# A change to a kernel

A Trainium2 kernel in raw Bass. Each change is traced through the code before it is run; then its result is given, and at the end why.

## The inputs

From the reference program:

~~~python
D_MODEL = 1024
BATCH = 1
SEQ = 1024
DEPTH = 4
N_MIXERS = 3
BLOCK_Q = 128
EPS = 1e-6
GLA_HEADS = 4
GLA_KEY_DIM = D_MODEL // 2
GLA_VAL_DIM = D_MODEL
GLA_DK = GLA_KEY_DIM // GLA_HEADS
GLA_DV = GLA_VAL_DIM // GLA_HEADS
GLA_GATE_RANK = 16
GLA_GATE_NORMALIZER = 16.0
GLA_CHUNK = 64
GLA_IN = 2 * GLA_KEY_DIM + 2 * GLA_VAL_DIM + GLA_GATE_RANK
MLA_HEADS = 16
MLA_Q_RANK = 256
MLA_KV_RANK = 128
MLA_NOPE = 128
MLA_ROPE = 64
MLA_V = 128
MLA_WIDTH = MLA_HEADS * MLA_V
MLA_IN = MLA_Q_RANK + MLA_KV_RANK + MLA_ROPE + MLA_WIDTH
ROPE_THETA = 10000.0
SB_HEADS = 16
SB_HEAD_DIM = 64
SB_WIDTH = SB_HEADS * SB_HEAD_DIM
SB_IN = 4 * SB_WIDTH
N_GLA_LAYERS = (DEPTH + 2) // 3
N_MLA_LAYERS = (DEPTH + 1) // 3
N_SB_LAYERS = DEPTH // 3
kernel_name = "interleaved_gla_mla_stickbreaking_trunk"
_drawn_inputs = setup_inputs
def setup_inputs(seed: int = 0) -> dict:
    key = jax.random.key(seed)
    ks = jax.random.split(key, 20)
    def w(k, shape, fan_in):
        return jax.random.normal(k, shape, jnp.float32) * (fan_in ** -0.5)
    def gain(k, shape):
        return 1.0 + 0.01 * jax.random.normal(k, shape, jnp.float32)
    nA, nB, nC = N_GLA_LAYERS, N_MLA_LAYERS, N_SB_LAYERS
    return {
        "x": jax.random.normal(ks[0], (BATCH, SEQ, D_MODEL), jnp.float32),
        "norm_g": gain(ks[1], (DEPTH, D_MODEL)),
        "final_g": gain(ks[2], (D_MODEL,)),
        "gla_w_in": w(ks[3], (nA, D_MODEL, GLA_IN), D_MODEL),
        "gla_w_gate2": w(ks[4], (nA, GLA_GATE_RANK, GLA_KEY_DIM), GLA_GATE_RANK),
        "gla_b_gate": 0.1 * jax.random.normal(ks[5], (nA, GLA_KEY_DIM), jnp.float32),
        "gla_norm_g": gain(ks[6], (nA, GLA_DV)),
        "gla_w_out": w(ks[7], (nA, GLA_VAL_DIM, D_MODEL), GLA_VAL_DIM),
        "mla_w_in": w(ks[8], (nB, D_MODEL, MLA_IN), D_MODEL),
        "mla_q_norm_g": gain(ks[9], (nB, MLA_Q_RANK)),
        "mla_kv_norm_g": gain(ks[10], (nB, MLA_KV_RANK)),
        "mla_w_uq": w(ks[11], (nB, MLA_Q_RANK, MLA_HEADS * (MLA_NOPE + MLA_ROPE)), MLA_Q_RANK),
        "mla_w_ukv": w(ks[12], (nB, MLA_KV_RANK, MLA_HEADS * (MLA_NOPE + MLA_V)), MLA_KV_RANK),
        "mla_w_out": w(ks[13], (nB, MLA_WIDTH, D_MODEL), MLA_WIDTH),
        "sb_w_in": w(ks[14], (nC, D_MODEL, SB_IN), D_MODEL),
        "sb_w_out": w(ks[15], (nC, SB_WIDTH, D_MODEL), SB_WIDTH),
    }
def setup_inputs(seed=0):
    import zlib
    import numpy as np
    out = dict(_drawn_inputs(seed))
    spreads = {}
    factors = {'norm_g': 2.99,
     'final_g': 5.568,
     'gla_norm_g': 6.571,
     'mla_q_norm_g': 8.0,
     'mla_kv_norm_g': 8.0}
    for name, (base, spread) in spreads.items():
        noise = np.random.default_rng([zlib.crc32(name.encode()), seed]).standard_normal(out[name].shape)
        drawn = base * np.exp(spread * noise) if base else spread * noise
        out[name] = __import__('jax').numpy.asarray(drawn.astype(out[name].dtype))
    for name, factor in factors.items():
        out[name] = (out[name] * factor).astype(out[name].dtype)
    return out
~~~

## The kernel

This version passes the check below. Parts that the changes do not touch are left out, as marked.

~~~python
from contextlib import ExitStack
import concourse.bass as bass
from concourse import mybir
from concourse.alu_op_type import AluOpType as ALU
ACT = mybir.ActivationFunctionType
F32 = mybir.dt.float32
F16 = mybir.dt.float16
AX_X = mybir.AxisListType.X
P = 128
D = 1024
KD = D // P
T = 1024
HALF = 512
TT = T // P
EPS = 1e-6
W_SCALE = 64.0
INV_W = 1.0 / W_SCALE
EXP_LN_TABLE = 6
GLA_HEADS, GLA_DK, GLA_DV, GLA_RANK = 4, 128, 256, 16
GLA_NORMALIZER = 16.0
GLA_SUB = 32
MLA_HEADS, MLA_NOPE, MLA_ROPE, MLA_V = 16, 128, 64, 128
# ... lines 23 to 38 left out
class Layer:
    NLOAD, NSPLIT = 2, 2
    PARTS = 4
    def __init__(self, nc, ctx, tag, net):
        self.nc, self.ctx, self.tag, self.net = nc, ctx, tag, net
        self.sems = []
        self.slabs = []
        self.units = []
# ... lines 47 to 58 left out
    def sem(self, name):
        s = self.ctx.enter_context(self.nc.semaphore(f"{self.tag}_{name}"))
        self.sems.append(s)
        return s
    def sb(self, name, shape, dt):
        return self.ctx.enter_context(self.nc.sbuf_tensor(f"{self.tag}_{name}", shape, dt))
    def slab(self, dram, cols, kinds, banks):
        s = len(self.slabs)
        self.slabs.append((dram, cols))
        out = [("w", s)]
        for kind, payload in kinds:
            n = len(self.units)
            b = banks[n % len(banks)]
            self.turn.append(1 + sum(u[3] == b for u in self.units))
            self.units.append((kind, payload, s, b))
            out.append(("u", n))
        self.last_unit_of[s] = len(self.units)
        return out
    def cut(self, items, names):
        out = []
        for it in items:
# ... lines 80 to 84 left out
    def open_early(self, items, units):
        out, rest, done = [], [], 0
        for it in items:
            early = it[0] != "u" and done < units
            (out if early else rest).append(it)
            done += it[0] == "part" and it[2] == self.PARTS - 2
        return out, rest
    def share(self, n, part, count):
        if n not in self.is_cut:
            return range(count)
        return range(count * part // self.PARTS, count * (part + 1) // self.PARTS)
    def finish_items(self, items):
# ... lines 97 to 107 stand in the diff
            if it[0] != "w":
                out.append(it)
        self.items = out
    def load_slab(self, sp, s):
        if s >= len(self.slabs):
            return
        dram, cols = self.slabs[s]
# ... lines 115 to 117 left out
        sp.dma_start(self.wf[s % self.NLOAD][:, 0:cols], dram).then_inc(self.w_loaded[s % self.NLOAD], 16)
# ... lines 119 to 124 left out
    def act_w(self, act, s):
        cols = self.slabs[s][1]
        act.wait_ge(self.w_loaded[s % self.NLOAD], 16 * (s // self.NLOAD + 1))
        if s >= self.NSPLIT:
            act.wait_ge(self.acc_ready, self.last_unit_of[s - self.NSPLIT])
            act.wait_ge(self.w_lo_done, s - self.NSPLIT + 1)
        act.activation(self.w_hi[s % self.NSPLIT][:, 0:cols], self.wf[s % self.NLOAD][:, 0:cols],
                       ACT.Copy, scale=W_SCALE).then_inc(self.w_hi_done, 1)
    def dve_w(self, dve, s):
        cols = self.slabs[s][1]
        dve.wait_ge(self.w_hi_done, s + 1)
        dve.scalar_tensor_tensor(out=self.w_lo[s % self.NSPLIT][:, 0:cols],
                                 in0=self.wf[s % self.NLOAD][:, 0:cols], scalar=W_SCALE,
                                 in1=self.w_hi[s % self.NSPLIT][:, 0:cols],
                                 op0=ALU.mult, op1=ALU.subtract).then_inc(self.w_lo_done, 1)
    def wait_unit(self, eng, n):
        eng.wait_ge(self.acc_free[self.units[n][3]], self.turn[n])
    def bank(self, b):
        return self.net.psum[:, b, :]
    def pe_begin_unit(self, pe, n, part):
        kind, payload, s, b = self.units[n]
# ... lines 146 to 150 left out
    def pe_feature_major(self, pe, n, part, act_hi, act_lo, blocks, half, width=P, col=0, stride=P):
# ... lines 152 to 155 left out
        last = len(blocks) - 1
        for i in self.share(n, part, len(blocks)):
# ... lines 158 to 161 left out
            mm = pe.matmul(out, wl[:, w], act_hi[:, k, tok], start=False, stop=(i == last))
            if i == last:
                mm.then_inc(self.acc_ready, 1)
    def pe_token_major(self, pe, n, part, act_hi, act_lo, blocks, half, col=0, stride=P):
        _, _, s, b = self.units[n]
        wh, wl = self.w_hi[s % self.NSPLIT], self.w_lo[s % self.NSPLIT]
        last = len(blocks) - 1
        for t in self.share(n, part, 4):
            tok = slice((4 * half + t) * P, (4 * half + t + 1) * P)
            out = self.bank(b)[:, t * P:(t + 1) * P]
            for i, k in enumerate(blocks):
# ... lines 173 to 175 left out
                mm = pe.matmul(out, act_lo[:, k, tok], wh[:, w], start=False, stop=(i == last))
# ... lines 177 to 180 left out
        L = self.layer = layer
# ... lines 182 to 188 left out
    def act(self, act, n, out):
        L, i = self.layer, self.order.index(n)
        b = self.buf[i % 2][:]
        act.wait_ge(L.acc_ready, n + 1)
        act.activation(out, L.bank(L.units[n][3]), ACT.Copy, scale=INV_W).then_inc(L.acc_free[L.units[n][3]], 1)
        act.wait_ge(self.clamped, i + 1)
        act.activation(b, b, ACT.Exp, scale=-1.0).then_inc(self.exp1, 1)
        act.wait_ge(self.exp1, i + 1)
        act.activation(b, b, ACT.Ln, bias=1.0).then_inc(self.ln, 1)
        act.wait_ge(self.ln, i + 1)
        act.activation(b, b, ACT.Exp, scale=-1.0).then_inc(self.sig, 1)
# ... lines 200 to 209 left out
    def wait_done(self, eng, n):
        eng.wait_ge(self.done, self.order.index(n) + 1)
# ... lines 212 to 215 left out
    def act(self, act, i, total, scale, eps, r):
        act.activation(r, total, ACT.Ln, scale=scale, bias=eps).then_inc(self.ln, 1)
        act.wait_ge(self.ln, i + 1)
        act.activation(r, r, ACT.Exp, scale=-0.5).then_inc(self.guess, 1)
    def dve_newton(self, dve, i, total, scale, m, r):
        dve.wait_ge(self.guess, i + 1)
        dve.scalar_tensor_tensor(out=m, in0=total, scalar=EPS / scale, in1=r, op0=ALU.add,
                                 op1=ALU.mult).then_inc(self.step, 1)
        dve.wait_ge(self.step, 3 * i + 1)
        dve.scalar_tensor_tensor(out=m, in0=m, scalar=-0.5 * scale, in1=r, op0=ALU.mult,
                                 op1=ALU.mult).then_inc(self.step, 1)
        dve.wait_ge(self.step, 3 * i + 2)
        dve.scalar_tensor_tensor(out=r, in0=m, scalar=1.5, in1=r, op0=ALU.add,
                                 op1=ALU.mult).then_inc(self.step, 1)
    def wait_done(self, eng, i):
        eng.wait_ge(self.step, 3 * i + 3)
class Norm:
    def __init__(self, layer, gain, m, r, xr):
        L = self.layer = layer
# ... lines 235 to 245 left out
    def act(self, act):
        L = self.layer
        for c in range(2):
            act.wait_ge(self.total, c + 1)
            self.rsqrt.act(act, c, L.bank(6 + c), 1.0 / D, L.net.eps[:], self.r[:, self.half(c)])
        for c in range(2):
            for k in range(KD):
                i = c * KD + k
                act.wait_ge(self.xr_ready[k % 2], i // 2 + 1)
                act.activation(L.net.h_hi[:, k, self.half(c)], self.xr[k % 4], ACT.Copy,
                               scale=self.gain[:, k:k + 1]).then_inc(self.hi_ready, 1)
    def make_xr(self, eng, c, k):
# ... lines 258 to 261 left out
        eng.tensor_tensor(self.xr[k % 4], self.layer.net.xT[:, k, self.half(c)],
                          self.r[:, self.half(c)], ALU.mult).then_inc(self.xr_ready[k % 2], 1)
# ... lines 264 to 268 left out
        L = self.layer
# ... lines 270 to 278 left out
    def lo(self, dve, c, k):
        dve.wait_ge(self.hi_ready, c * KD + k + 1)
        dve.scalar_tensor_tensor(out=self.layer.net.h_lo[:, k, self.half(c)], in0=self.xr[k % 4],
                                 scalar=self.gain[:, k:k + 1], in1=self.layer.net.h_hi[:, k, self.half(c)],
                                 op0=ALU.mult, op1=ALU.subtract).then_inc(self.lo_ready, 1)
    def wait_h(self, eng, c):
        eng.wait_ge(self.lo_ready, KD * (c + 1))
class Residual:
    def __init__(self, layer, sq):
        L = self.layer = layer
        self.sq = sq
        self.sq_ready, self.sum_ready = L.sem("sq_ready"), L.sem("sum_ready")
    def dve(self, dve, n):
        L = self.layer
# ... lines 293 to 295 left out
        dve.scalar_tensor_tensor(out=x, in0=L.bank(b), scalar=INV_W, in1=x, op0=ALU.mult,
                                 op1=ALU.add).then_inc(L.acc_free[b], 1)
    def act(self, act, n):
        L = self.layer
        _, (k, c, final, *_), _, b = L.units[n]
# ... lines 301 to 324 stand in the diff
        self.hi_ready = layer.sem("split_hi")
        self.order = []
    def number(self, n):
        self.order.append(n)
    def act(self, act, n, hi, scale, src=None):
        L = self.layer
        act.wait_ge(L.acc_ready, n + 1)
        act.activation(hi, L.bank(L.units[n][3]) if src is None else src, ACT.Copy,
                       scale=scale).then_inc(self.hi_ready, 1)
    def dve(self, dve, n, hi, lo, scale, src=None):
        L = self.layer
        b = L.units[n][3]
        dve.wait_ge(self.hi_ready, self.order.index(n) + 1)
        dve.scalar_tensor_tensor(out=lo, in0=L.bank(b) if src is None else src, scalar=scale, in1=hi,
                                 op0=ALU.mult, op1=ALU.subtract).then_inc(L.acc_free[b], 1)
# ... lines 340 to 361 left out
def clear_semaphores(nc, sems):
    numbers = sorted(s.num for s in sems)
    first = 0
    for i in range(1, len(numbers) + 1):
        if i == len(numbers) or numbers[i] != numbers[i - 1] + 1:
            nc.gpsimd.sem_clear(range(numbers[first], numbers[i - 1] + 1))
            first = i
    nc.all_engine_barrier()
class StickBreaking:
# ... lines 371 to 377 left out
        self.nc, self.net = nc, net
# ... lines 379 to 381 left out
            self.y_hi, self.y_lo = sb("y_hi", [P, KD, T], F16), sb("y_lo", [P, KD, T], F16)
# ... lines 383 to 419 left out
            self.yt_ready = sem("yt_ready")
            self.yh_ready = sem("yh_ready")
            self.yl_ready = sem("yl_ready")
# ... lines 423 to 428 left out
        L, out, later = self.L, [], []
# ... lines 430 to 464 left out
    def build_items(self, w_in, w_out):
        L = self.L
        filler = L.cut(self.projections(0, w_in), ("q", "k", "v", "g"))
        first_gate = next(i for i, it in enumerate(filler) if it[0] == "part" and L.units[it[1]][0] == "g") - 1
        items = [("start",)] + filler[:first_gate] + [("z", 0), ("lh", 0), ("ll", 0), ("z", 1)]
        filler = filler[first_gate:]
        main = []
        for p in range(self.PAIRS):
            for i, step in enumerate(self.attention(p)):
                if i == self.SHIFT:
                    items += weave(main, filler, lambda it: it[0] in ("u", "part"))
                    filler = L.cut(self.projections(p + 1, w_in), ("q", "k", "v", "g")) if p + 1 < self.PAIRS else []
# ... lines 477 to 484 stand in the diff
        L.finish_items(items)
    def where(self, s):
# ... lines 487 to 493 left out
    def pe(self, pe, kind, *a):
        L, net = self.L, self.net
# ... lines 496 to 498 left out
        elif kind in ("u", "part"):
            n, part = (*a, L.PARTS - 1)[:2]
            name, payload, _, _ = L.units[n]
            L.pe_begin_unit(pe, n, part)
            if name == "x":
                k, c, _ = payload
                pe.wait_ge(self.yl_ready, 2 * (L.share(n, part, KD)[-1] + 1))
# ... lines 506 to 514 left out
        elif kind == "z":
# ... lines 516 to 520 left out
            for h in range(2):
# ... lines 522 to 527 left out
                mm = pe.matmul(out, k, self.q_ll[:, p % 2, h, q], start=False, stop=True)
            mm.then_inc(self.z_ready, 1)
        elif kind == "t":
            s, = a
            _, first, _, _, _, off = self.where(s)
# ... lines 533 to 535 left out
            for h in range(2):
# ... lines 537 to 539 left out
                mm = pe.matmul(out, self.from_here[:], self.Ll[s % 2][:, h, off:HALF], start=False, stop=True,
                               skip_group_check=True)
            mm.then_inc(self.s_ready, 1)
        elif kind == "c":
            s, = a
            _, _, last, _, _, off = self.where(s)
# ... lines 546 to 553 left out
        elif kind == "pv":
            s, = a
            p, first, last, _, j, off = self.where(s)
# ... lines 557 to 572 left out
        L, net = self.L, self.net
# ... lines 574 to 635 left out
        L, net = self.L, self.net
# ... lines 637 to 707 left out
        L = self.L
# ... lines 709 to 741 left out
        L = self.L
# ... lines 743 to 762 left out
class LatentAttention:
    GROUP = 4
    ROPE_X = MLA_ROPE // 2
# ... lines 766 to 769 left out
        self.nc, self.net, self.w = nc, net, w
# ... lines 771 to 774 left out
            self.y_hi, self.y_lo = sb("y_hi", [P, 2 * self.GROUP, T], F16), sb("y_lo", [P, 2 * self.GROUP, T], F16)
# ... lines 776 to 814 left out
            self.yh_ready, self.yl_ready = sem("yh_ready"), sem("yl_ready")
# ... lines 816 to 819 left out
    ACC = [5, 6, 7]
# ... lines 821 to 825 left out
    def add_slab(self, dram, cols, units):
        L, out, later = self.L, [], []
        for it in L.slab(dram, cols, units, self.ACC):
# ... lines 829 to 834 left out
            name, payload, _, _ = L.units[n]
# ... lines 836 to 842 left out
            elif name in ("qr", "kr"):
                self.ropes.append((name[0], *payload))
# ... lines 845 to 847 left out
    def head_items(self, h):
# ... lines 849 to 851 left out
        for it in self.add_slab(self.w["up"][h], 512, [(n, (h, c)) for n in ("qn", "kn", "v") for c in range(2)]):
            out.append(it)
# ... lines 854 to 863 stand in the diff
        L = self.L
        latent = [self.add_slab(self.w["latent"][b], 1024, [("c", (b, c)) for c in range(2)]) for b in range(3)]
# ... lines 866 to 870 left out
        at = next(i for i, it in enumerate(ahead) if it[0] == "u") + 1
        items += ahead[:at] + [("rope", 0), ("rope", 1)] + ahead[at:] + self.head_items(0)
        last = MLA_HEADS * TT - 1
        items += [("s", 0), ("m", 0)]
        main, filler = [], []
        for t in range(last + 1):
            h, i = divmod(t, TT)
            if i == 0:
                if h + 1 < MLA_HEADS:
                    filler += self.head_items(h + 1)
                if h >= self.GROUP:
                    filler += self.out_items(h // self.GROUP - 1, h % self.GROUP)
                if 1 <= h < MLA_HEADS - 1:
                    filler += self.gate_items(h + 1)
            if i == TT - 1:
                items += weave(main, L.cut(filler, ("x", "g")), self.pe_cost)
                main, filler = [], []
            main += [("s", t + 1)] if t < last else []
            main += [("d", t)]
            main += [("m", t + 1)] if t < last else []
            main += [("t", t), ("e", t), ("gap", 1)]
# ... lines 892 to 899 stand in the diff
    def place_gates(self, items):
        out, taken, open_, units, done = [], [], [], 0, -1
        for item in items:
            if item[0] == "gz":
                taken.append((item[1], TT * (self.L.units[item[1]][1][0] - 1) - 1))
            elif item[0] != "g2":
                out.append(item)
# ... lines 907 to 924 left out
    def pe(self, pe, kind, *a):
        L, net = self.L, self.net
# ... lines 927 to 929 left out
        elif kind in ("u", "part"):
            n, part = (*a, L.PARTS - 1)[:2]
            name, payload, _, _ = L.units[n]
            L.pe_begin_unit(pe, n, part)
            c = payload[1]
            if name == "x":
                group = payload[3]
# ... lines 937 to 952 left out
        elif kind == "sums":
            part, = a
            blocks = ((0, 1), (2,))[part]
            for c in range(2):
                pe.wait_ge(self.csq_ready, 2 * blocks[-1] + c + 1)
                for b in blocks:
                    sq = self.csq[:, b * T + c * HALF:b * T + (c + 1) * HALF]
                    mm = pe.matmul(L.bank(2 * part + c), net.ones[:], sq, start=(b == blocks[0]),
# ... lines 961 to 1014 left out
        half = slice(c * HALF, (c + 1) * HALF)
# ... lines 1016 to 1021 left out
        half = slice(c * HALF, (c + 1) * HALF)
# ... lines 1023 to 1026 left out
        L, net = self.L, self.net
# ... lines 1028 to 1124 left out
        half = slice(c * HALF, (c + 1) * HALF)
        src = self.cf[:, b * T + c * HALF:b * T + (c + 1) * HALF]
# ... lines 1127 to 1129 left out
    def act(self, act, kind, *a):
        L, net = self.L, self.net
# ... lines 1132 to 1136 left out
        elif kind == "latent":
# ... lines 1138 to 1142 left out
            for i in ((0, 1, 2, 3), (4, 5))[part]:
                b, c = divmod(i, 2)
                act.wait_ge(self.cr_ready, i + 1)
                hi, _, src = self.latent_parts(b, c)
                act.activation(hi, src, ACT.Copy, scale=self.cgain[:, b:b + 1]).then_inc(self.chi, 1)
        elif kind == "u":
            n, = a
            name, payload, _, b = L.units[n]
# ... lines 1151 to 1153 left out
            elif name == "c":
                L.wait_unit(act, n)
                at = slice(payload[0] * T + c * HALF, payload[0] * T + (c + 1) * HALF)
# ... lines 1157 to 1165 left out
        elif kind == "gz":
            n, = a
            h = L.units[n][1][0]
            if h >= 2:
                act.wait_ge(self.yt_ready, 2 * (h - 1))
            self.gate.act(act, n, self.gate_out(n))
        elif kind == "rope":
# ... lines 1173 to 1178 left out
            act.activation(hi, s, ACT.Copy).then_inc(self.rhi, 1)
# ... lines 1180 to 1190 left out
        elif kind == "e":
# ... lines 1192 to 1196 left out
            act.activation(self.pt_hi[t % 2][:, 0:w], self.pair(t)[:, 0:w], ACT.Copy).then_inc(self.pth_ready, 1)
        elif kind == "pv":
            t, = a
            if t % 4 == 3:
                h, c = divmod(t // 4, 2)
                act.wait_ge(self.yt_ready, t // 4 + 1)
                if h >= 2 * self.GROUP:
                    act.wait_ge(L.acc_ready, self.group_end[h // self.GROUP - 2])
                act.activation(self.y_hi[:, h % (2 * self.GROUP), c * HALF:(c + 1) * HALF], self.yt[:],
# ... lines 1206 to 1212 stand in the diff
        L, net = self.L, self.net
        if kind == "start":
            pool.memset(self.ident[:], 1.0).then_inc(self.consts, 1)
# ... lines 1216 to 1224 left out
        elif kind == "latent":
            part, = a
            for i in ((0, 1, 2, 3), (4, 5))[part]:
                b, c = divmod(i, 2)
                self.crs.wait_done(pool, 2 * part + c)
                src = self.latent_parts(b, c)[2]
                pool.tensor_tensor(src, src, self.cr[part][:, c * HALF:(c + 1) * HALF],
                                   ALU.mult).then_inc(self.cr_ready, 1)
        elif kind == "rope":
# ... lines 1234 to 1237 left out
            pool.tensor_tensor(s, s, b, ALU.add).then_inc(self.rsum, 1)
# ... lines 1239 to 1241 left out
        elif kind == "pv":
            t, = a
            if t % 4 == 3:
                h, c = divmod(t // 4, 2)
                at = slice(c * HALF, (c + 1) * HALF)
                slot = h % (2 * self.GROUP)
                pool.wait_ge(self.yh_ready, t // 4 + 1)
                pool.tensor_tensor(self.y_lo[:, slot, at], self.yt[:], self.y_hi[:, slot, at],
                                   ALU.subtract).then_inc(self.yl_ready, 1)
    def sync(self, sp, kind, *a):
        L = self.L
# ... lines 1253 to 1261 left out
        elif kind == "rope":
# ... lines 1263 to 1270 left out
            for j in range(2):
                for x in range(2):
                    rows = slice(x * MLA_ROPE + j * self.ROPE_X, x * MLA_ROPE + (j + 1) * self.ROPE_X)
                    for part, src in enumerate((self.st_hi, self.st_lo)):
                        at = (2 * x + part) * self.ROPE_X
                        sp.dma_start(self.qr[at:at + self.ROPE_X, (2 * p + j) % 4, half],
                                     src[rows, half]).then_inc(self.stacked[p % 2], 16)
class GatedLinear:
    NC = T // P
    NSUB = P // GLA_SUB
    ACC = [0, 1]
    def __init__(self, nc, net, tag, w, gain_row, head_gain):
        self.nc, self.net, self.w = nc, net, w
# ... lines 1284 to 1287 left out
            self.y_hi, self.y_lo = sb("y_hi", [P, KD, T], F16), sb("y_lo", [P, KD, T], F16)
# ... lines 1289 to 1296 left out
            self.qe, self.kt = sb("qe", [P, T], F32), sb("kt", [P, T], F32)
            self.kd = sb("kd_token_major", [P, self.NC, GLA_DK], F32)
            self.at = sb("attn_T", [P, self.NC, P], F32)
            self.state = sb("state", [P, self.NC, GLA_DV], F32)
# ... lines 1301 to 1320 left out
            self.osq, self.osum, self.ototal = sem("osq"), sem("osum"), sem("ototal")
            self.on_ready, self.yt_ready, self.yh_ready, self.yl_ready = (
                sem("on_ready"), sem("yt_ready"), sem("yh_ready"), sem("yl_ready"))
# ... lines 1324 to 1327 left out
    def add_slab(self, dram, cols, units):
        L, out, later = self.L, [], []
        for it in L.slab(dram, cols, units, self.ACC):
            out.append(it)
            if it[0] == "u":
                n = it[1]
                name, payload, _, _ = L.units[n]
# ... lines 1335 to 1349 left out
    def build_items(self):
        L = self.L
# ... lines 1352 to 1354 left out
        main = []
        for i in range(TT):
            main += [("gap", 1), ("lg", i)]
        items += weave(main + [("gap", 1)], L.cut(ahead, names), cost)
        for h in range(GLA_HEADS):
            main = [("b", h), ("gap", 2), ("ek", h), ("eq", h), ("gap", 3), ("ed", h), ("aq", h, 0), ("gap", 4)]
            for j in range(self.NSUB):
                main += [("a", h, j)]
                if j == 0:
                    main += [("edT", h)]
                if j + 1 < self.NSUB:
                    main += [("aq", h, j + 1)]
                main += [("gap", 3)]
            filler = self.project("g", h, 0) + self.project("g", h, 1)
# ... lines 1369 to 1382 stand in the diff
    def banks(self, b, n=2):
        return self.net.psum[:, b:b + n, :].rearrange("p a b -> p (a b)")
    def kv_out(self, c):
        return self.net.psum[:, (2, 3, 6, 7)[c // 2], (c % 2) * GLA_DV:(c % 2 + 1) * GLA_DV]
    def pe(self, pe, kind, *a):
        L, net = self.L, self.net
# ... lines 1389 to 1391 left out
        elif kind in ("u", "part"):
            n, part = (*a, L.PARTS - 1)[:2]
# ... lines 1394 to 1400 stand in the diff
            self.norm.wait_h(pe, c)
            if name == "a_low":
                L.pe_feature_major(pe, n, part, net.h_hi, net.h_lo, range(KD), c, width=GLA_RANK, stride=GLA_RANK)
            elif name == "v":
                L.pe_token_major(pe, n, part, net.h_hi, net.h_lo, range(KD), c)
            else:
                L.pe_feature_major(pe, n, part, net.h_hi, net.h_lo, range(KD), c)
        elif kind == "lg":
# ... lines 1409 to 1412 left out
            if i >= 2:
                pe.wait_ge(self.sp_ready, i - 1)
            pe.matmul(L.bank(2 + i % 2), self.a_low[0:GLA_RANK + 1, i * P:(i + 1) * P], self.wg2,
                      start=True, stop=True).then_inc(self.lg_ready, 1)
        elif kind == "b":
            h, = a
            pe.wait_ge(self.sp_ready, TT)
            if h:
                pe.wait_ge(self.ors.step, 6 * h)
            for c in range(self.NC):
                mm = pe.matmul(self.banks(2)[:, c * P:(c + 1) * P], self.sp[:, c, h * GLA_DK:(h + 1) * GLA_DK],
                               self.tri[:], start=True, stop=True)
            mm.then_inc(self.b_psum, 1)
        elif kind == "edT":
            h, = a
            pe.wait_ge(self.kd_feat, h + 1)
            if h:
                pe.wait_ge(self.on_ready, 2 * h)
            for c in range(self.NC):
                mm = pe.transpose(self.banks(6)[:, c * P:(c + 1) * P], self.e[0][:, c * P:(c + 1) * P], self.ident[:])
            mm.then_inc(self.kd_psum, 1)
        elif kind == "a":
# ... lines 1435 to 1438 left out
            if h and j == 0:
                pe.wait_ge(self.on_ready, 2 * h)
            lo = j * GLA_SUB
            for c in range(self.NC):
                keys = slice(c * P + lo, c * P + lo + GLA_SUB)
                out = self.banks(4)[lo:lo + GLA_SUB, c * P + lo:(c + 1) * P]
                mm = pe.matmul(out, self.kt[:, keys], self.qt[:, c * (P - lo):(c + 1) * (P - lo)], start=True, stop=True)
            mm.then_inc(self.a_psum, 1)
        elif kind == "kv":
# ... lines 1448 to 1452 left out
                    L.wait_unit(pe, self.unit["v", h, c, d])
            for c in range(self.NC - 1):
# ... lines 1455 to 1479 stand in the diff
        return b[:, :, m:m + 1]
    def dve(self, dve, kind, *a):
        L, net = self.L, self.net
# ... lines 1483 to 1487 left out
        elif kind == "u":
            n, = a
            name, payload, _, b = L.units[n]
# ... lines 1491 to 1498 left out
            if name == "a_low":
                dve.wait_ge(self.consts, 7)
                out, src, scale = self.a_low[0:GLA_RANK, half], L.bank(b)[0:GLA_RANK, :], INV_W
            else:
# ... lines 1503 to 1507 left out
                out, src = (self.q if name == "q" else self.k)[:, half], L.bank(b)
                scale = INV_W * GLA_DK ** -0.5 if name == "q" else INV_W
            dve.tensor_scalar(out, src, scale, None, ALU.mult).then_inc(L.acc_free[b], 1)
# ... lines 1511 to 1514 left out
        elif kind == "lg":
            i, = a
            dve.wait_ge(self.lg_ready, i + 1)
            if i >= 2:
                dve.wait_ge(self.sp_ready, i - 1)
            buf = self.e[0][:, (i % 2) * HALF:(i % 2 + 1) * HALF]
            dve.tensor_scalar(buf, L.bank(2 + i % 2), -40.0, None, ALU.max).then_inc(self.lg_c, 1)
            dve.wait_ge(self.lg_l, i + 1)
            dve.scalar_tensor_tensor(out=self.sp[:, i, :], in0=L.bank(2 + i % 2), scalar=-1.0, in1=buf,
                                     op0=ALU.mult, op1=ALU.max).then_inc(self.sp_ready, 1)
        elif kind == "b":
# ... lines 1526 to 1532 stand in the diff
                dve.wait_ge(self.blast_ready, h)
            dve.tensor_copy(self.b[:], self.banks(2)).then_inc(self.b_ready, 1)
        elif kind == "ek":
            h, = a
            dve.wait_ge(self.b_ready, h + 1)
            if h:
                dve.wait_ge(self.ototal, 2 * h)
# ... lines 1540 to 1542 left out
            dve.tensor_tensor(e4, b4[:, :, m:m + 1].broadcast_to([P, self.NC * self.NSUB, GLA_SUB]), b4,
                              ALU.subtract).then_inc(self.argk, 1)
# ... lines 1545 to 1547 left out
            dve.tensor_tensor(self.kt[:], self.k[:], self.e[0][:], ALU.mult).then_inc(self.kt_ready, 1)
        elif kind == "ed":
# ... lines 1550 to 1552 left out
            dve.tensor_tensor(self.e[0][:].rearrange("p (c t) -> p c t", t=P),
                              b3[:, :, P - 1:P].broadcast_to([P, self.NC, P]), b3,
                              ALU.subtract).then_inc(self.argd, 1)
            dve.wait_ge(self.ed, h + 1)
            dve.tensor_tensor(self.e[0][:], self.k[:], self.e[0][:], ALU.mult).then_inc(self.kd_feat, 1)
        elif kind == "aq":
# ... lines 1559 to 1561 left out
            view = self.qt[:, 0:self.NC * n].rearrange("p (c t) -> p c t", t=n)
            b3 = self.b[:].rearrange("p (c t) -> p c t", t=P)[:, :, P - n:P]
            q3 = self.q[:].rearrange("p (c t) -> p c t", t=P)[:, :, P - n:P]
            if i:
                dve.wait_ge(self.a_psum, i)
# ... lines 1567 to 1573 stand in the diff
        elif kind == "a":
            h, j = a
            i = h * self.NSUB + j
            n = P - j * GLA_SUB
            dve.wait_ge(self.a_psum, i + 1)
            rows = slice(j * GLA_SUB, (j + 1) * GLA_SUB)
            if h:
                dve.wait_ge(self.o_psum, 2 * h)
            ps = self.banks(4)[rows, :].rearrange("p (c t) -> p c t", t=P)[:, :, P - n:P]
            dve.tensor_tensor(self.at[rows, :, P - n:P], ps,
                              self.mask[rows, P - n:P].unsqueeze(1).broadcast_to([GLA_SUB, self.NC, n]),
                              ALU.mult).then_inc(self.a_ready, 1)
        elif kind == "kv":
            h, = a
            dve.wait_ge(self.blast_ready, h + 1)
            if h:
                dve.wait_ge(self.o_psum, 2 * h)
            for c in range(self.NC - 1):
                dve.wait_ge(self.kv_psum, 7 * h + min(7, 2 * (c // 2) + 2))
                if c == 0:
                    dve.tensor_copy(self.state[:, 1, :], self.kv_out(0)).then_inc(self.state_ready, 1)
                    continue
                dve.wait_ge(self.state_ready, 7 * h + c)
                dve.scalar_tensor_tensor(out=self.state[:, c + 1, :], in0=self.state[:, c, :],
# ... lines 1598 to 1628 stand in the diff
            act.wait_ge(self.gain_in, 64)
            self.norm.act(act)
        elif kind == "w":
            L.act_w(act, *a)
        elif kind == "u":
            n, = a
            name, payload, _, b = L.units[n]
            if name == "v":
                h, c, d = payload
                act.wait_ge(L.acc_ready, n + 1)
                if h >= 2:
                    act.wait_ge(self.o_psum, 2 * (h - 1))
                act.activation(self.v[:, h % 2, 4 * c:4 * c + 4, d * P:(d + 1) * P],
                               L.bank(b).rearrange("p (t d) -> p t d", d=P), ACT.Copy,
                               scale=INV_W).then_inc(L.acc_free[b], 1)
            elif name == "x":
                self.resid.act(act, a[0])
# ... lines 1646 to 1652 stand in the diff
            buf = self.e[0][:, (i % 2) * HALF:(i % 2 + 1) * HALF]
            act.wait_ge(self.lg_c, i + 1)
            act.activation(buf, buf, ACT.Exp, scale=-1.0).then_inc(self.lg_e, 1)
# ... lines 1656 to 1661 left out
        elif kind == "eq":
            h, = a
            act.wait_ge(self.b_ready, h + 1)
            if h:
                act.wait_ge(self.on_ready, 2 * h)
            last = self.b[:].rearrange("p (c t) -> p c t", t=P)[:, :, P - 1:P]
            act.activation(self.blast[:].unsqueeze(2), last, ACT.Exp).then_inc(self.blast_ready, 1)
# ... lines 1669 to 1673 left out
        elif kind == "edT":
            h, = a
            act.wait_ge(self.kd_psum, h + 1)
            if h:
                act.wait_ge(self.kv_psum, 7 * h)
            act.activation(self.kd[:].rearrange("p c d -> p (c d)"), self.banks(6), ACT.Copy).then_inc(self.kd_ready, 1)
        elif kind == "aq":
            h, j = a
            n = self.NC * (P - j * GLA_SUB)
# ... lines 1683 to 1705 stand in the diff
            pool.memset(self.ident[:], 1.0).then_inc(self.consts, 1)
            pool.memset(self.tri[:], -1.0 / GLA_NORMALIZER).then_inc(self.consts, 1)
            pool.memset(self.mask[:], 1.0).then_inc(self.consts, 1)
            pool.memset(self.a_low, 1.0)
            pool.memset(self.at[:], 0.0)
# ... lines 1711 to 1721 left out
        elif kind == "eq":
            h, = a
            pool.wait_ge(self.eq, h + 1)
# ... lines 1725 to 1731 stand in the diff
        if kind == "start":
            gain_row, head_gain = self.rows
            sp.dma_start(self.gain[:], gain_row).then_inc(self.gain_in, 16)
            sp.dma_start(self.hgain[:], head_gain).then_inc(self.gain_in, 16)
# ... lines 1736 to 1739 left out
class Net:
    def __init__(self, nc, ctx):
        def sb(name, shape, dt):
            return ctx.enter_context(nc.sbuf_tensor(name, shape, dt))
# ... lines 1744 to 1746 left out
        self.ssum, self.ones = sb("ssum", [P, T], F32), sb("ones", [P, P], F32)
        self.eps = sb("eps", [P, 1], F32)
        self.psum = ctx.enter_context(nc.psum_tensor("psum", [P, 8, HALF], F32))
def load_stream(nc, net, x_in):
    with ExitStack() as ctx:
        x_loaded = [ctx.enter_context(nc.semaphore(f"x_loaded{k}")) for k in range(KD)]
        ones_set = ctx.enter_context(nc.semaphore("ones_set"))
        sq_ready = ctx.enter_context(nc.semaphore("sq0_ready"))
        sum_ready = ctx.enter_context(nc.semaphore("sum0_ready"))
        sq = ctx.enter_context(nc.sbuf_tensor("sq0", [P, 2, T], F32))
        with nc.Block() as block:
# ... lines 1758 to 1762 left out
            def _(pool):
                pool.memset(net.ones[:], 1.0).then_inc(ones_set, 1)
                pool.memset(net.eps[:], EPS).then_inc(ones_set, 1)
# ... lines 1766 to 1783 left out
def store_result(nc, net, gain_row, out, stored):
    with ExitStack() as ctx:
        def sem(name):
            return ctx.enter_context(nc.semaphore(f"final_{name}"))
# ... lines 1788 to 1796 left out
        half = [slice(c * HALF, (c + 1) * HALF) for c in range(2)]
# ... lines 1798 to 1831 left out
        net = Net(nc, ctx)
# ... lines 1833 to 1839 left out
def column_blocks(w, cols=128):
# ... lines 1841 to 1903 left out
~~~

## The check

Each version is built for the chip and then run in the instruction-level simulator with its race detector on. The run must end, and the outputs must be finite and agree with the reference within bounds. A version can fail by a data race, a semaphore race, a deadlock, NaN or inf, wrong values, a read of memory that it has not written, or a refusal by the build. The simulator fills memory that was never written with NaN and refuses most reads of bytes that still belong to an earlier tile.

## Change 1, to the kernel above

~~~diff
--- before.py
+++ after.py
@@ -97,11 +97,16 @@
         where = {it[1]: i for i, it in enumerate(items) if it[0] == "w"}
         moved = {}
         first = {}
+        last = {}
         for i, it in enumerate(items):
             if it[0] in ("u", "part"):
                 first.setdefault(self.units[it[1]][2], i)
+                last[self.units[it[1]][2]] = i
         for s in where:
-            moved.setdefault(first[s - 1] if s else 0, []).append(("w", s))
+            at = first[s - 1] if s else 0
+            if s >= self.NSPLIT:
+                at = max(at, last[s - self.NSPLIT] + 1)
+            moved.setdefault(at, []).append(("w", s))
         out = []
         for i, it in enumerate(items):
             out += moved.get(i, [])
@@ -301,24 +306,26 @@
         if not final:
             return
         act.wait_ge(L.acc_free[b], L.turn[n])
-        i = 2 * k + c
         if k == 0:
             out = L.net.ssum[:, c * HALF:(c + 1) * HALF]
         else:
-            out = self.sq[c][:]
-            if k > 1:
-                act.wait_ge(self.sum_ready, i - 3)
+            out = self.sq[k % 2][:]
+            if k > 2:
+                act.wait_ge(self.sum_ready, self.sums_before(k - 1, c))
+            elif c:
+                act.wait_ge(self.sum_ready, self.sums_before(1, c))
         act.activation(out, L.net.xT[:, k, c * HALF:(c + 1) * HALF], ACT.Square).then_inc(self.sq_ready, 1)
+    def sums_before(self, k, c):
+        return c * (KD - 1) + k - 1
     def pool(self, pool, n):
         _, (k, c, final, *_), _, _ = self.layer.units[n]
         if not final or k == 0:
             return
         s = self.layer.net.ssum[:, c * HALF:(c + 1) * HALF]
-        i = 2 * k + c
-        pool.wait_ge(self.sq_ready, i + 1)
-        if i >= 4:
-            pool.wait_ge(self.sum_ready, i - 3)
-        pool.tensor_tensor(s, s, self.sq[c][:], ALU.add).then_inc(self.sum_ready, 1)
+        pool.wait_ge(self.sq_ready, c * KD + k + 1)
+        if k > 1:
+            pool.wait_ge(self.sum_ready, self.sums_before(k, c))
+        pool.tensor_tensor(s, s, self.sq[k % 2][:], ALU.add).then_inc(self.sum_ready, 1)
 class Split:
     def __init__(self, layer):
         self.layer = layer
@@ -477,8 +484,9 @@
                     main = []
                 main += step
         last = []
-        for k in range(KD):
-            last += L.slab(w_out[k], 1024, [("x", (k, c, True)) for c in range(2)], [5, 6, 7])
+        for c in range(2):
+            for k in range(KD):
+                last += L.slab(w_out[k], 1024, [("x", (k, c, True))], [5, 6, 7])
         early, last = L.open_early(L.cut(last, ("x",)), 2)
         items += weave(main, early, lambda it: it[0] == "part")
         items += [("pv", self.PAIRS * len(self.STEPS) - 1)] + last
@@ -854,10 +862,10 @@
             if h % 2 == 0 and it[0] == "u" and self.L.units[it[1]][0] == "qn":
                 out.append(("rope", 2 + h + self.L.units[it[1]][1][1]))
         return out
-    def out_items(self, group, part):
+    def out_items(self, group, part, halves=range(2)):
         final = group == MLA_HEADS // self.GROUP - 1
         items = self.L.slab(self.w["out"][group * 4 + part], 1024,
-                            [("x", (2 * part + k, c, final, group)) for k in range(2) for c in range(2)], self.ACC)
+                            [("x", (2 * part + k, c, final, group)) for k in range(2) for c in halves], self.ACC)
         self.group_end[group] = len(self.L.units)
         return items
     def build_items(self):
@@ -892,8 +900,9 @@
             main += [("pv", t - 1)] if t else []
         items += [it for it in main if it[0] != "gap"]
         tail = []
-        for part in range(4):
-            tail += self.out_items(MLA_HEADS // self.GROUP - 1, part)
+        for c in range(2):
+            for part in range(4):
+                tail += self.out_items(MLA_HEADS // self.GROUP - 1, part, (c,))
         early, tail = L.open_early(L.cut(tail, ("x",)), 3)
         items += early + [("pv", last)] + tail
         L.finish_items(self.place_gates(items))
@@ -1206,7 +1215,7 @@
                                ACT.Copy).then_inc(self.yh_ready, 1)
     def act_x(self, act, n):
         k, c, final, group = self.L.units[n][1]
-        if final and (k, c) in ((0, 0), (1, 0)):
+        if final and (k, c) in ((1, 0), (2, 0)):
             act.wait_ge(self.rlo, len(self.ropes))
         self.resid.act(act, n)
     def pool(self, pool, kind, *a):
@@ -1369,14 +1378,15 @@
             if h + 1 < GLA_HEADS:
                 filler += self.project("v", h + 1, 0)
             items += weave(main, L.cut(filler, names), cost)
-            main = [("kv", h), ("gap", 4), ("o", h), ("sq", h), ("gap", 5), ("on", h), ("gap", 4), ("y", h, 0),
-                    ("gap", 2), ("y", h, 1), ("gap", 4)]
+            main = [("kv", h), ("gap", 4), ("o", h, 0), ("sq", h, 0), ("o", h, 1), ("sq", h, 1), ("gap", 5),
+                    ("on", h, 0), ("on", h, 1), ("gap", 4), ("y", h, 0), ("gap", 2), ("y", h, 1), ("gap", 4)]
             if h + 1 < GLA_HEADS:
                 filler = L.cut(self.project("v", h + 1, 1) + self.project("q", h + 1) + self.project("k", h + 1), names)
                 items += weave(main, filler, cost)
         last = []
-        for k in range(KD):
-            last += L.slab(self.w["out"][k], 1024, [("x", (k, c, True)) for c in range(2)], self.ACC)
+        for c in range(2):
+            for k in range(KD):
+                last += L.slab(self.w["out"][k], 1024, [("x", (k, c, True))], self.ACC)
         early, last = L.open_early(L.cut(last, ("x",)), 2)
         items += weave(main, early, cost) + last
         L.finish_items(items)
@@ -1394,7 +1404,7 @@
             name, payload, _, _ = L.units[n]
             L.pe_begin_unit(pe, n, part)
             if name == "x":
-                pe.wait_ge(self.yl_ready, L.share(n, part, KD)[-1] + 1)
+                pe.wait_ge(self.yl_ready, self.y_count(L.share(n, part, KD)[-1], payload[1]))
                 L.pe_feature_major(pe, n, part, self.y_hi, self.y_lo, range(KD), payload[1])
                 return
             c = payload[1]
@@ -1455,25 +1465,26 @@
                 pe.matmul(self.kv_out(c), self.kd[:, c, :], self.v[:, h % 2, c, :], start=True,
                           stop=True).then_inc(self.kv_psum, 1)
         elif kind == "o":
-            h, = a
+            h, c = a
             pe.wait_ge(self.a_ready, self.NSUB * (h + 1))
             pe.wait_ge(self.state_ready, 7 * (h + 1))
             pe.wait_ge(self.qe_ready, h + 1)
             for d in range(2):
                 cols = slice(d * P, (d + 1) * P)
-                for c in range(self.NC):
-                    out = self.banks(4 + 2 * d)[:, c * P:(c + 1) * P]
-                    mm = pe.matmul(out, self.v[:, h % 2, c, cols], self.at[:, c, :], start=True, stop=(c == 0))
-                    if c:
-                        mm = pe.matmul(out, self.state[:, c, cols], self.qe[:, c * P:(c + 1) * P],
+                for i in range(4 * c, 4 * c + 4):
+                    out = self.banks(4 + 2 * d)[:, i * P:(i + 1) * P]
+                    mm = pe.matmul(out, self.v[:, h % 2, i, cols], self.at[:, i, :], start=True, stop=(i == 0))
+                    if i:
+                        mm = pe.matmul(out, self.state[:, i, cols], self.qe[:, i * P:(i + 1) * P],
                                        start=False, stop=True)
-                mm.then_inc(self.o_psum, 1)
+            mm.then_inc(self.o_psum, 1)
         elif kind == "on":
-            h, = a
-            pe.wait_ge(self.osum, h + 1)
-            for c in range(2):
-                pe.matmul(L.bank(2 + c), net.ones[:], self.e[0][:, c * HALF:(c + 1) * HALF], start=True,
-                          stop=True).then_inc(self.ototal, 1)
+            h, c = a
+            pe.wait_ge(self.osum, 2 * h + c + 1)
+            pe.matmul(L.bank(2 + c), net.ones[:], self.e[0][:, c * HALF:(c + 1) * HALF], start=True,
+                      stop=True).then_inc(self.ototal, 1)
+    def y_count(self, k, c):
+        return 4 * (k // 2) + 2 * c + k % 2 + 1
     def ref(self, j):
         b = self.b[:].rearrange("p (c t) -> p c t", t=P)
         m = j * GLA_SUB + GLA_SUB // 2
@@ -1526,7 +1537,7 @@
             h, = a
             dve.wait_ge(self.b_psum, h + 1)
             if h:
-                dve.wait_ge(self.yl_ready, 2 * h)
+                dve.wait_ge(self.yl_ready, 4 * h)
                 dve.wait_ge(self.eq, h)
                 dve.wait_ge(self.argd, h)
                 dve.wait_ge(self.argq, self.NSUB * h)
@@ -1567,7 +1578,7 @@
             if j == 0:
                 dve.wait_ge(self.qe_ready, h + 1)
                 if h:
-                    dve.wait_ge(self.osum, h)
+                    dve.wait_ge(self.osum, 2 * h)
             dve.tensor_tensor(view, b3, self.ref(j).broadcast_to([P, self.NC, n]), ALU.subtract).then_inc(self.argq, 1)
             dve.wait_ge(self.eqt, i + 1)
             dve.tensor_tensor(view, view, q3, ALU.mult).then_inc(self.qt_ready, 1)
@@ -1598,31 +1609,33 @@
                                          scalar=self.blast[:, c:c + 1], in1=self.kv_out(c), op0=ALU.mult,
                                          op1=ALU.add).then_inc(self.state_ready, 1)
         elif kind == "sq":
-            h, = a
-            dve.wait_ge(self.osq, 2 * h + 2)
-            dve.tensor_tensor(self.e[0][:], self.e[0][:], self.e[1][:], ALU.add).then_inc(self.osum, 1)
+            h, c = a
+            half = slice(c * HALF, (c + 1) * HALF)
+            dve.wait_ge(self.osq, 4 * h + 2 * c + 2)
+            dve.tensor_tensor(self.e[0][:, half], self.e[0][:, half], self.e[1][:, half],
+                              ALU.add).then_inc(self.osum, 1)
         elif kind == "on":
-            h, = a
-            for c in range(2):
-                half = slice(c * HALF, (c + 1) * HALF)
-                self.ors.dve_newton(dve, 2 * h + c, L.bank(2 + c), 1.0 / GLA_DV, self.e[1][:, half], self.kt[:, half])
-            self.ors.wait_done(dve, 2 * h + 1)
-            for d in range(2):
-                if d == 0:
-                    dve.wait_ge(self.o_psum, 2 * h + 2)
-                out = (self.qe, self.b)[d]
-                dve.tensor_tensor(out[:], self.banks(4 + 2 * d), self.kt[:], ALU.mult).then_inc(self.on_ready, 1)
+            h, c = a
+            half = slice(c * HALF, (c + 1) * HALF)
+            self.ors.dve_newton(dve, 2 * h + c, L.bank(2 + c), 1.0 / GLA_DV, self.e[1][:, half], self.kt[:, half])
+            self.ors.wait_done(dve, 2 * h + c)
+            dve.wait_ge(self.o_psum, 2 * h + c + 1)
+            for d, out in enumerate((self.qe, self.b)):
+                mul = dve.tensor_tensor(out[:, half], L.bank(4 + 2 * d + c), self.kt[:, half], ALU.mult)
+            mul.then_inc(self.on_ready, 1)
         elif kind == "y":
-            h, d = a
-            n = 2 * h + d
-            src = (self.qe, self.b)[d]
-            dve.wait_ge(self.on_ready, n + 1)
-            for c in range(2):
+            h, c = a
+            half = slice(c * HALF, (c + 1) * HALF)
+            dve.wait_ge(self.on_ready, 2 * h + c + 1)
+            for d, src in enumerate((self.qe, self.b)):
                 self.gate.wait_done(dve, self.unit["g", h, c, d])
-            dve.scalar_tensor_tensor(out=src[:], in0=src[:], scalar=self.hgain[:, d:d + 1], in1=self.sg[:, d, :],
-                                     op0=ALU.mult, op1=ALU.mult).then_inc(self.yt_ready, 1)
-            dve.wait_ge(self.yh_ready, n + 1)
-            dve.tensor_tensor(self.y_lo[:, n, :], src[:], self.y_hi[:, n, :], ALU.subtract).then_inc(self.yl_ready, 1)
+                dve.scalar_tensor_tensor(out=src[:, half], in0=src[:, half], scalar=self.hgain[:, d:d + 1],
+                                         in1=self.sg[:, d, half], op0=ALU.mult,
+                                         op1=ALU.mult).then_inc(self.yt_ready, 1)
+            for d, src in enumerate((self.qe, self.b)):
+                dve.wait_ge(self.yh_ready, 4 * h + 2 * c + d + 1)
+                dve.tensor_tensor(self.y_lo[:, 2 * h + d, half], src[:, half], self.y_hi[:, 2 * h + d, half],
+                                  ALU.subtract).then_inc(self.yl_ready, 1)
     def act(self, act, kind, *a):
         L, net = self.L, self.net
         if kind == "start":
@@ -1646,7 +1659,7 @@
         elif kind == "gz":
             n, = a
             h = L.units[n][1][0]
-            act.wait_ge(self.yt_ready, 2 * h) if h else act.wait_ge(self.sp_ready, TT)
+            act.wait_ge(self.yt_ready, 4 * h) if h else act.wait_ge(self.sp_ready, TT)
             self.gate.act(act, n, self.gate_out(n))
         elif kind == "lg":
             i, = a
@@ -1683,23 +1696,22 @@
             act.wait_ge(self.argq, h * self.NSUB + j + 1)
             act.activation(self.qt[:, 0:n], self.qt[:, 0:n], ACT.Exp).then_inc(self.eqt, 1)
         elif kind == "sq":
-            h, = a
+            h, c = a
+            half = slice(c * HALF, (c + 1) * HALF)
+            act.wait_ge(self.o_psum, 2 * h + c + 1)
+            act.wait_ge(self.kd_psum, h + 1)
             for d in range(2):
-                act.wait_ge(self.o_psum, 2 * h + 2)
-                act.wait_ge(self.kd_psum, h + 1)
-                act.activation(self.e[d][:], self.banks(4 + 2 * d), ACT.Square).then_inc(self.osq, 1)
+                act.activation(self.e[d][:, half], L.bank(4 + 2 * d + c), ACT.Square).then_inc(self.osq, 1)
         elif kind == "on":
-            h, = a
-            for c in range(2):
-                half = slice(c * HALF, (c + 1) * HALF)
-                act.wait_ge(self.ototal, 2 * h + c + 1)
-                self.ors.act(act, 2 * h + c, L.bank(2 + c), 1.0 / GLA_DV, net.eps[:], self.kt[:, half])
+            h, c = a
+            act.wait_ge(self.ototal, 2 * h + c + 1)
+            self.ors.act(act, 2 * h + c, L.bank(2 + c), 1.0 / GLA_DV, net.eps[:], self.kt[:, c * HALF:(c + 1) * HALF])
         elif kind == "y":
-            h, d = a
-            n = 2 * h + d
-            src = (self.qe, self.b)[d]
-            act.wait_ge(self.yt_ready, n + 1)
-            act.activation(self.y_hi[:, n, :], src[:], ACT.Copy).then_inc(self.yh_ready, 1)
+            h, c = a
+            half = slice(c * HALF, (c + 1) * HALF)
+            for d, src in enumerate((self.qe, self.b)):
+                act.wait_ge(self.yt_ready, 4 * h + 2 * c + d + 1)
+                act.activation(self.y_hi[:, 2 * h + d, half], src[:, half], ACT.Copy).then_inc(self.yh_ready, 1)
     def pool(self, pool, kind, *a):
         L = self.L
         if kind == "start":
@@ -1725,7 +1737,7 @@
             for c in range(2):
                 L.wait_unit(pool, self.unit["q", h, c])
             if h:
-                pool.wait_ge(self.yl_ready, 2 * h)
+                pool.wait_ge(self.yl_ready, 4 * h)
             pool.tensor_tensor(self.qe[:], self.q[:], self.e[1][:], ALU.mult).then_inc(self.qe_ready, 1)
     def sync(self, sp, kind, *a):
         L = self.L
~~~

### Trace

1. Hunks in order.
 - `finish_items`: "w" positions become `max(first[s-1], last[s-NSPLIT]+1)`.
 - `Residual`: `sq[k % 2]` replaces `sq[c]`; `sq_ready` and `sum_ready` are renumbered for c-major order.
 - Stick-breaking, latent tail and GLA output slabs become c-major and are loaded once per half.
 - `act_x`: the `rlo` wait moves to (1,0) and (2,0).
 - GLA: `o`, `sq`, `on`, `y` go by half c. Touched are banks 2 to 7, `e`, `kt`, `qe`, `b`, `sg`, `y_hi`/`y_lo`, and the counts of `o_psum`, `osq`, `osum`, `ototal`, `on_ready`, `yt_ready`, `yh_ready`, `yl_ready`.

2. Weight placement. In the GLA tail each slab holds one unit. With `open_early(..., 2)` the early list is w0, three parts of unit 0, w1, three parts of unit 1; u0, u1 and w2 onward stay in the rest. Could w2 block Act before `y` finishes? `act_w` waits `acc_ready` for slab 0's unit, whose last part needs the late `y`. By `first[s-1]` alone w2 would stand inside the early region. Now `last[0]+1` puts it directly after u0. w3 gets max(first[2], last[1]+1), which is first[2], ahead of its own first use. w1 needs the slab before the tail, already issued. Positions rise with s, so `w_hi_done` and `w_lo_done` keep slab order.

3. Latent tail. Slabs now carry two units, so three early units span tail slabs 0 and 1. Tail slab 2 is placed after unit 1's "u", in the rest. The filler slabs precede the early list, so tail slab 1 waits only for finished units. k runs 0 to 7 for each c through `2 * part + k`. The PE lines for x are partly left out, but payload format and the slab's contents are unchanged.

4. Squares. Act order is (0..7, c=0), then (0..7, c=1), giving `sq_ready` = 8c+k+1. Pool makes seven adds per half; after (k,c) `sum_ready` = 7c+k.
 - Act at (3,0) reuses sq[1] from k=1 and waits `sums_before(2,0)` = 1: right.
 - (2,0) uses sq[0] for the first time.
 - (1,1) reuses sq[1] from (7,0) and waits 7. (2,1) waits 7 too, which covers sq[0] from (6,0).
 - (7,1) waits `sums_before(6,1)` = 12, the add of (5,1).
 - Pool at (1,1) waits `sq_ready` 10, past the ssum write at 9. Pool at (7,1) waits 13, the add of (6,1).
 No stale or overwritten buffer results.

5. The `rlo` wait leaves (0,0). That unit's square writes only `net.ssum`; the first sq write is (1,0), into sq[1], and it waits. Could ssum be shared with the rope scratch? The allocation of ssum in Net is separate, and the last ropes feed head 14/15 scores through `stacked`, long before this Act instruction. The ordering remains.

6. GLA `o`. For c=0, i runs 0..3, writing bank 4 (d=0) and bank 6 (d=1); for c=1, banks 5 and 7. `L.bank(4 + 2*d + c)` matches. Matmuls complete in order by the Trainium skill's TensorE page, so one increment on the last covers both d. There are still two per head, so the retained waits `2 * h` and `2 * (h - 1)` mean whole heads. Act reading banks 4 and 6 beside PE writing 5 and 7 is no collision: different banks. Each write of 6 and 7 follows `state_ready` 7(h+1), so the kv results there are consumed.

7. `sq`. Act posts `osq` twice per c; DVE waits 4h+2c+2: 2, 4, then 16 for h=3, c=1. `kd_psum` protects e[0]. One e[1] reader was Pool, whose `qe_ready` precedes `o_psum`; PE's `a` matmuls precede `o_psum` too. DVE adds the half and posts `osum` 2h+c+1, which PE awaits. `aq` waits 2h, equal to all earlier heads. The halves of e[0] read by PE and written by Act are disjoint.

8. `on`. ones matmul c writes bank 2+c, `ototal` = 2h+c+1, and Act waits exactly that. Newton's index 2h+c stays consecutive, leaving PE's `ors.step` wait of 6h right. DVE overwrites `qe[:, half]` while PE may still run o(h,1): does it hit bytes PE reads? o(h,0) reads columns 0..511 and o(h,1) reads 512..1023; DVE waits `o_psum` 2h+c+1. The halves separate them. `b`'s Act reader finishes before `qe_ready`, hence before `o_psum`. `kt`'s PE readers precede `a_ready`.

9. Only the d=1 multiply posts `on_ready`. The next `y` reads `qe` from d=0. VectorE is strict FIFO by the skill's PSUM page, and that multiply is both intervening and waited upon. Two posts per head match the retained `2 * h` waits in `edT`, `a` and `eq`.

10. `y`. The `yt_ready` order is 4h+2c+d+1; Act waits that number, posts `yh_ready`, and DVE waits the same number. DVE writes both d products before awaiting Act, so there is no cycle. Gate units for both d lie in earlier filler. `gz` waits 4h, so sg is consumed. `b` on DVE and `qe` on Pool wait 4h of `yl_ready`.

11. x reads. `y_count(7,0)` = 12+0+1+1 = 14 and `y_count(7,1)` = 16; k=5, c=0 gives 10, head 2's half 0. Each covers all smaller k in that half. Unit 0 may finish while y(3,1) runs on DVE. Can a square then overwrite a buffer y still uses? The square waits `acc_free`, posted by DVE's residual, which stands after y(3,1) in DVE's queue. Closed.

12. Left-out lines could hold an old count of a renamed semaphore (pieces of `ek`, `eq`, `aq`, `cost`); the printed lines show none. The half-wise overwrite of `qe` beside o(h,1) is the riskiest new access, closed by `dve.wait_ge(self.o_psum, 2 * h + c + 1)` and disjoint halves. The forecast is a pass.

Verdict before the run: it passes the check (chance of passing: 85 in 100).

### Result

The version passed the check. It also gave the right result on a Trainium2 chip.

## Why change 1 passed

A near version failed with a data race:

~~~text
PsumBankConflict: PSUM bank conflict (core 0): PE WRITE(psum) and the earlier DVE READ(psum) both use PSUM bank 6, partitions 0-31, and nothing orders them: the earlier instruction is DVE instruction #99 and engine PE is only synchronized with DVE instructions through #96.
[cut]
~~~

From that version to this one:

~~~diff
--- before.py
+++ after.py
@@ -1468,5 +1468,5 @@
             h, c = a
             pe.wait_ge(self.a_ready, self.NSUB * (h + 1))
-            pe.wait_ge(self.state_ready, 7 * h + (3 if c == 0 else 7))
+            pe.wait_ge(self.state_ready, 7 * (h + 1))
             pe.wait_ge(self.qe_ready, h + 1)
             for d in range(2):
~~~

The easiest place to break is the half-wise `o`. With c = 0 it writes `self.banks(4 + 2 * d)` for i = 0 to 3, so banks 4 and 6. Its states are only `self.state[:, 1]` to `[:, 3]`, ready at `state_ready` 7h + 3, which makes a shorter wait look enough.

Bank 6 has another user. `kv_out(c)` takes `(2, 3, 6, 7)[c // 2]`, so DVE reads bank 6 for c = 4 and 5 and bank 7 for c = 6, and each of the seven reads posts one `state_ready`. At 7h + 3 only c = 0, 1 and 2 are done. `pe.wait_ge(self.state_ready, 7 * (h + 1))` holds the first half until all seven are done.

The near version waited for `3 if c == 0`, and its message shows the result: a PE write against DVE read #99 in bank 6, with PE synchronized only through #96. In the printed code, the only DVE reads of bank 6 between the c = 2 update and the `on` step, which needs this `o` to have finished, are the c = 4 and c = 5 state updates. `a_ready` and `qe_ready` do not cover it, since the `a` reads precede `kv` on DVE and Pool posts `qe_ready`.

The rule that two engines must be ordered on one PSUM bank and quadrant comes from the message and the Trainium skill's PSUM page. The wait value comes from the code.

The trace in hindsight. The forecast was right. Step 6 decided it: banks 4 and 6 for c = 0, and writes of 6 and 7 held until `state_ready` 7(h+1), which is the protection the near run confirms. It did not spell out that c = 4 and 5 are the bank 6 reads. Step 12 ranked the `qe` overwrite beside o(h,1) as riskiest, but that overlap cannot occur, and the near run points to bank 6.

Steps 8 and 12 are false in one premise: that PE may still run o(h,1) while DVE overwrites `qe[:, half]` for c = 0. The items put `("sq", h, 1)` before `("on", h, 0)`, DVE's `sq` for c = 1 waits for `osq` 4h + 4, and Act posts that only after `o_psum` 2h + 2, so both halves of `o` are finished by then. The disjoint halves are true but are not what closes the access. Step 3 (PE x lines), step 5 (timing of the ropes and the buffer behind the moved `rlo` wait), step 11 (what `sq` shares memory with) and step 12 rested partly on left-out lines. The pass settles those doubts for the checker; the chip run gave the right result too.

To carry over. When a PSUM-writing step is split in halves and a wait might be shortened to the data each half reads, check also which earlier reads of the written banks that wait was ordering.
